# A change to a kernel

A Trainium2 kernel in raw Bass for eight cores. Each change is traced through the code before it is run; then its result is given, and at the end why.

## The inputs

From the reference program:

~~~python
D_MODEL = 1024
BATCH = 4
SEQ = 4096
DEPTH = 1
GRID_W = 64
NA_HEADS = 8
NA_HEAD_DIM = 64
NA_WIDTH = NA_HEADS * NA_HEAD_DIM
NA_WIN_ROWS = 8
NA_WIN_COLS = 16
F_GROUPS = 4
F_GROUP_DIM = 128
F_WIDTH = F_GROUPS * F_GROUP_DIM
MEM_TOKENS = 256
MEM_HEADS = 4
MEM_HEAD_DIM = 128
MEM_WIDTH = MEM_HEADS * MEM_HEAD_DIM
N_BRANCHES = 3
D_FF = 4 * D_MODEL
IN_WIDTH = 3 * NA_WIDTH + F_WIDTH + MEM_WIDTH + N_BRANCHES * D_MODEL
EPS = 1e-6
NEG_INF = -1e30
def setup_inputs(seed: int = 0) -> dict:
    key = jax.random.key(seed)
    ks = jax.random.split(key, 20)
    f32 = jnp.float32
    def w(k, shape, fan_in):
        return jax.random.normal(k, shape, f32) * (fan_in ** -0.5)
    def gain(k, n):
        return 1.0 + 0.02 * jax.random.normal(k, (n,), f32)
    return {
        "x": jax.random.normal(ks[0], (BATCH, SEQ, D_MODEL), f32),
        "mem": jax.random.normal(ks[1], (BATCH, MEM_TOKENS, D_MODEL), f32),
        "norm1_g": gain(ks[2], D_MODEL),
        "w_in": w(ks[3], (D_MODEL, IN_WIDTH), D_MODEL),
        "b_gate": 0.01 * jax.random.normal(ks[4], (N_BRANCHES * D_MODEL,), f32),
        "na_q_g": gain(ks[5], NA_HEAD_DIM),
        "na_k_g": gain(ks[6], NA_HEAD_DIM),
        "na_rpb": 0.1 * jax.random.normal(ks[7], (NA_HEADS, 2 * NA_WIN_ROWS - 1, 2 * NA_WIN_COLS - 1), f32),
        "w_na_o": w(ks[8], (NA_WIDTH, D_MODEL), NA_WIDTH),
        "w_f": w(ks[9], (F_WIDTH, D_MODEL), F_WIDTH),
        "mem_norm_g": gain(ks[10], D_MODEL),
        "w_mem_kv": w(ks[11], (D_MODEL, 2 * MEM_WIDTH), D_MODEL),
        "mem_q_g": gain(ks[12], MEM_HEAD_DIM),
        "mem_k_g": gain(ks[13], MEM_HEAD_DIM),
        "w_mem_o": w(ks[14], (MEM_WIDTH, D_MODEL), MEM_WIDTH),
        "w_out": w(ks[15], (D_MODEL, D_MODEL), D_MODEL),
        "norm2_g": gain(ks[16], D_MODEL),
        "w_ff1": w(ks[17], (D_MODEL, D_FF), D_MODEL),
        "w_ff2": w(ks[18], (D_FF, D_MODEL), D_FF),
    }
~~~

## The kernel

This version passes the check below. Parts that the changes do not touch are left out, as marked.

~~~python
from contextlib import ExitStack
import numpy as np
import ml_dtypes
import concourse.bass as bass
import concourse.mybir as mybir
from concourse.bass_utils import run_bass_kernel_spmd
F32 = mybir.dt.float32
BF16 = mybir.dt.bfloat16
AF = mybir.ActivationFunctionType
ALU = mybir.AluOpType
EPS = 1e-6
NEG = -1e30
D = 1024
# ... lines 14 to 21 left out
V_G1, V_G2, V_GM, V_BG, V_QG, V_KG, V_MQG, V_MKG = 0, 8, 16, 24, 48, 49, 50, 51
NVEC = 64
NBLK = 17
MEM_BLK = 5
def _mixed(*lists):
    return [it for its in zip(*lists) for it in its]
def _tb(kind, tb):
    return [(kind, tb, hp) for hp in range(4)]
# ... lines 30 to 35 left out
NORMED = [i for i, it in enumerate(ITEMS) if it[0] in ("k", "q", "mk")]
UNIT = {i: u for u, i in enumerate(NORMED)}
# ... lines 38 to 52 left out
SB = [0]
for _n in range(64):
    SB.append(SB[-1] + (na_band(_n % 16)[1] + 1) // 2)
SCORE_BANKS, OUT_BANKS = (0, 1, 2, 7), (3, 4)
H0, H1 = slice(0, 64), slice(64, 128)
HT_OFF = 0
R1_OFF = 32768
KT_OFF, VA_OFF, QT_OFF = R1_OFF, R1_OFF + 9216, R1_OFF + 18576
KM_OFF, VM_OFF = R1_OFF + 26768, R1_OFF + 27792
W0 = R1_OFF + 28816
ARENA = W0 + 43008
def build():
# ... lines 65 to 71 left out
    wmq_d = dram("w_mq", [128, 8, 512], F32)
    wg_d = dram("w_gate", [8, 128, 4096], F32)
    w_f = dram("w_f", [512, D], F32)
    w_mem_kv = dram("w_mem_kv", [D, D], F32)
    w_out = dram("w_out", [D, D], F32)
# ... lines 77 to 88 left out
    with st:
        def sb(n, s, d):
            return st.enter_context(nc.sbuf_tensor(n, s, d))
        def sem(n):
            return st.enter_context(nc.semaphore(n))
# ... lines 94 to 99 left out
        vec = sb("vec", [128, NVEC], F32)
# ... lines 101 to 103 left out
        ps = [st.enter_context(nc.psum_tensor("ps%d" % i, [128, 512], F32)) for i in range(8)]
        psb = [p[:].bitcast(BF16) for p in ps]
        ident, blk64, ones, row_dft = cst[:, 0, :], cst[:, 1, :], cst[:, 2, :], cst[:, 3, :]
        HT = reg(HT_OFF, 32768).rearrange("p (k t) -> p k t", k=8)
        KT = reg(KT_OFF, 9216).rearrange("p (h t) -> p h t", h=4)
        Va = reg(VA_OFF, NFR * 520).rearrange("p (f h e) -> p f h e", f=NFR, h=8)
        QT = reg(QT_OFF, 8192).rearrange("p (h t) -> p h t", h=4)
        kmT = reg(KM_OFF, 1024).rearrange("p (h t) -> p h t", h=4)
        vm = reg(VM_OFF, 1024).rearrange("p (c d) -> p c d", c=2)
# ... lines 113 to 127 left out
        nab = [reg(o, 3328).rearrange("p (c q) -> p c q", c=26) for o in (W0 + 26624, W0 + 15616)]
# ... lines 129 to 133 left out
        wmq = reg(QT_OFF, 4096).rearrange("p (k c) -> p k c", k=8)
        mtq = [regf(QT_OFF + 4096 + 1024 * i, 512) for i in range(3)]
        omT = reg(W0 + 8192, 8192).rearrange("p (k t) -> p k t", k=4)
        mqb = [reg(W0 + 24576 + 512 * i, 512) for i in range(2)]
        pt = [reg(W0 + 25600 + 512 * i, 512) for i in range(4)]
        msq = [reg(W0 + 27648 + 512 * i, 512) for i in range(2)]
        mtf = [regf(W0 + 28672 + 1024 * i, 512) for i in range(4)]
        Z = reg(W0 + 16384, 8192).rearrange("p (m t) -> p m t", m=4)
# ... lines 142 to 144 left out
        Wf2 = reg(R1_OFF + 8192, 4096).rearrange("p (m c) -> p m c", m=4)
        wf = reg(R1_OFF + 12288, 4096).rearrange("p (g c) -> p g c", g=4)
        cwf = reg(R1_OFF + 16384, 11 * 128).rearrange("p (n c) -> p n c", n=11)
        wout = reg(R1_OFF + 12288, 8192).rearrange("p (k c) -> p k c", k=8)
        tmpf = [regf(R1_OFF + 20480 + 1024 * i, 512) for i in range(6)]
        mT = upper
        x1 = [regf(W0 + 8192 * ((tb + 3) % 4), 4096).rearrange("p (k t) -> p k t", k=8) for tb in range(4)]
        nsq = [reg(R1_OFF + 8192 + 512 * i, 512) for i in range(4)]
# ... lines 153 to 158 left out
        def h_rows(k, r0, n):
            return HT[:, k, r0 * 64:(r0 + n) * 64]
        d_cst = sem("d_cst")
        d_x = [sem("d_x%d" % i) for i in range(3)]
        d_xa = sem("d_xa")
        d_wqkv = [sem("d_wqkv%d" % i) for i in range(3)]
        d_wkv, d_wu = sem("d_wkv"), sem("d_wu")
        v_vec2, v_one = sem("v_vec2"), sem("v_one")
        a_sq, p_ss, a_ln, a_rs, v_h = sem("a_sq"), sem("p_ss"), sem("a_ln"), sem("a_rs"), sem("v_h")
        p_it, v_it = sem("p_it"), sem("v_it")
        f_sq, f_s, f_ln, f_ex = sem("f_sq"), sem("f_s"), sem("f_ln"), sem("f_ex")
        v_wu, g_qz, v_qz = sem("v_wu"), sem("g_qz"), sem("v_qz")
        d_nab, a_nab = [sem("d_nab%d" % i) for i in range(2)], sem("a_nab")
        p_s, a_e, v_pm, p_o = sem("p_s"), sem("a_e"), sem("v_pm"), sem("p_o")
        v_r, v_on, p_ot, a_ot = sem("v_r"), sem("v_on"), sem("p_ot"), sem("a_ot")
        p_u, v_u, p_x, a_x = sem("p_u"), sem("v_u"), sem("p_x"), sem("a_x")
        d_xo = [sem("d_xo%d" % i) for i in range(4)]
        d_xt, d_tab, p_z, az, vz = sem("d_xt"), sem("d_tab"), sem("p_z"), sem("a_z"), sem("v_z")
        d_wmq, p_mq, v_mq = sem("d_wmq"), sem("p_mq"), sem("v_mq")
# ... lines 178 to 184 stand in the diff
        p_x1, v_x1 = sem("p_x1"), sem("v_x1")
        n_sq, n_s, n_ln, n_rs, v_ht = sem("n_sq"), sem("n_s"), sem("n_ln"), sem("n_rs"), sem("v_ht")
        d_w1, d_w2 = [sem("d_w1_%d" % i) for i in range(2)], [sem("d_w2_%d" % i) for i in range(2)]
# ... lines 188 to 193 stand in the diff
                e.wait_ge(az, 2 * b + (1 if i == 0 else 2))
            else:
                e.wait_ge(vz, 3 * b + i)
        def sync_prog(e):
            e.dma_start(out=cst[:], in_=cst_d).then_inc(d_cst, 16)
            e.dma_start(out=vec[:], in_=vecs_d).then_inc(d_cst, 16)
            e.dma_start(out=xb[0][:, 0:1024], in_=xt_d[0][:, 0:1024]).then_inc(d_xa, 16)
            e.dma_start(out=xb[0][:, 1024:2048], in_=xt_d[0][:, 1024:2048]).then_inc(d_x[0], 16)
            for n in range(1, NBLK):
                if n == 2:
                    e.wait_ge(d_wqkv[2], 16)
                if n >= 3:
                    e.wait_ge(v_h, 8 * (n - 2))
                src = memt_d if n == MEM_BLK else xt_d[h_block(n)]
                e.dma_start(out=xb[n % 3], in_=src).then_inc(d_x[n % 3], 16)
            e.wait_ge(p_it, len(ITEMS))
            e.dma_start(out=ftab, in_=tab_d).then_inc(d_tab, 16)
            for i in range(32):
                e.wait_ge(a_x, i + 1)
# ... lines 213 to 220 left out
            e.dma_start(out=cwf, in_=cwf_d).then_inc(d_cwf, 16)
            def load_x(tb):
                for h in range(2):
                    e.dma_start(out=x1[tb][:, :, h * 256:(h + 1) * 256], in_=xt_d[2 * tb + h].rearrange("p (k t) -> p k t", k=8)).then_inc(d_xr[tb], 16)
            e.wait_ge(v_mo, 16)
# ... lines 226 to 229 left out
            for i in range(32):
                tb, d = i // 8, i % 8
                if d % 2 == 1 and i < 30:
                    e.wait_ge(v_f2, 7 * 32 + i + 1)
                    e.dma_start(out=y[tb, :, d - 1:d + 1, :], in_=x1[tb][:, d - 1:d + 1, :]).then_inc(d_y, 16)
                elif i >= 30:
                    e.wait_ge(v_f2, 7 * 32 + i + 1)
                    e.dma_start(out=y[tb, :, d, :], in_=x1[tb][:, d, :]).then_inc(d_y, 16)
            e.wait_ge(d_y, 17 * 16)
        def gpsimd_prog(e):
# ... lines 240 to 246 left out
            e.wait_ge(p_it, LAST_MEM + 1)
            e.dma_start(out=wuf, in_=wu_d[:, 0:4, :]).then_inc(d_wu, 16)
            e.wait_ge(v_wu, 4)
            e.dma_start(out=wuf, in_=wu_d[:, 4:8, :]).then_inc(d_wu, 16)
            e.wait_ge(v_wu, 8)
            e.dma_start(out=nab[0], in_=nab_d[0]).then_inc(d_nab[0], 16)
            e.wait_ge(p_it, LAST_Q + 1)
            e.memset(qzf[0].bitcast(F32), 0.0).then_inc(g_qz, 1)
            e.wait_ge(p_it, len(ITEMS))
            e.memset(qzf[1].bitcast(F32), 0.0).then_inc(g_qz, 1)
            for hp in range(1, 4):
                if hp == 1:
                    e.wait_ge(v_it, len(ITEMS))
                    e.wait_ge(v_h, 8 * NBLK)
# ... lines 261 to 269 stand in the diff
                e.dma_start(out=wg[dc], in_=wg_d[dc]).then_inc(d_wg[dc], 16)
            for i in range(16):
                e.wait_ge(m_cp, i + 1)
                if i >= 2:
                    e.wait_ge(m_s, i - 1)
                e.tensor_tensor(out=msq[i % 2], in0=mtq[i % 3], in1=mtq[i % 3], op=ALU.mult).then_inc(m_sq, 1)
            e.wait_ge(p_z, 20)
            e.dma_start(out=w1s[0], in_=w1_d[0]).then_inc(d_w1[0], 16)
            e.dma_start(out=w2s[0], in_=w2_d[0]).then_inc(d_w2[0], 16)
            e.wait_ge(p_wf, 8)
            e.dma_start(out=wout, in_=wview(w_out)).then_inc(d_wout, 16)
            for dc in range(2, 8):
                e.wait_ge(p_y, 12 * (dc - 1))
                e.dma_start(out=wg[dc % 2], in_=wg_d[dc]).then_inc(d_wg[dc % 2], 16)
            for grp in range(1, 8):
                s = grp % 2
                if grp == 1:
                    e.wait_ge(p_y, 96)
                    e.wait_ge(d_xr[3], 32)
                else:
                    e.wait_ge(p_f2, 32 * (grp - 1))
                e.dma_start(out=w1s[s], in_=w1_d[grp]).then_inc(d_w1[s], 16)
                e.dma_start(out=w2s[s], in_=w2_d[grp]).then_inc(d_w2[s], 16)
        def wait_bank_read(e, g):
            grp, i = g // 48, g % 48
            if i < 16:
                e.wait_ge(a_rl, 16 * grp + i + 1)
# ... lines 297 to 303 stand in the diff
            def token_sums(n):
                out = ps[7][:, (n % 2) * 256:(n % 2) * 256 + 256]
                if n == 0:
                    e.wait_ge(a_sq, 1)
                else:
                    e.wait_ge(a_sq, n + 2)
                if n >= 1:
                    e.wait_ge(a_ln, n)
                for k in range(8):
                    if n == 0 and k == 4:
                        e.wait_ge(a_sq, 2)
                    ins = e.matmul(out, lhsT=ones, rhs=sq[n % 2][:, k * 256:(k + 1) * 256], start=(k == 0), stop=(k == 7))
                ins.then_inc(p_ss, 1)
            def head_sums(i):
# ... lines 318 to 321 left out
                mat = ones if ITEMS[i][0] == "mk" else blk64
                e.matmul(ps[5 + u % 2][:, :n], lhsT=mat, rhs=hsq[u % 2][:, :n], start=True, stop=True).then_inc(f_s, 1)
            def project(i):
                kind, a, b = it = ITEMS[i]
                n = item_cols(it)
                out = ps[i % 5][:, :n]
# ... lines 328 to 335 left out
                for k in range(8):
                    if i == 0:
                        e.wait_ge(v_h, k + 1)
                    if kind == "v":
                        ins = e.matmul(out, lhsT=h_rows(k, 2 * a, 2), rhs=wqkv[2][:, k, :], start=(k == 0), stop=(k == 7))
                    elif kind == "mk":
                        ins = e.matmul(out, lhsT=wkv[:, k, b * 128:(b + 1) * 128], rhs=hm[:, k, :], start=(k == 0), stop=(k == 7))
                    elif kind == "mv":
                        ins = e.matmul(out, lhsT=hm[:, k, a * 128:(a + 1) * 128], rhs=wkv[:, k, 512:1024], start=(k == 0), stop=(k == 7))
                    else:
                        w = wqkv["qkv".index(kind)][:, k, b * 128:(b + 1) * 128]
                        ins = e.matmul(out, lhsT=w, rhs=h_rows(k, 8 * a, n // 64), start=(k == 0), stop=(k == 7))
                ins.then_inc(p_it, 1)
# ... lines 349 to 357 left out
            def fourier_in(i, half):
                if half == 0 and i >= 2:
                    e.wait_ge(a_x, i - 1)
                for k in range(4 * half, 4 * half + 4):
                    ins = e.matmul(ps[5 + i % 2][:], lhsT=HT[:, k, i:4096:32], rhs=wu[:, k, :], start=(k == 0), stop=(k == 7))
                if half == 1:
                    ins.then_inc(p_u, 1)
            def row_transform(i):
                e.wait_ge(v_u, i + 1)
                e.matmul(ps[5 + i % 2][:], lhsT=row_dft, rhs=Ur[i % 2], start=True, stop=True).then_inc(p_x, 1)
            def scores(n):
                hp, tl = n // 16, n % 16
                b0, nb, voff = na_band(tl)
                if tl == 0:
                    e.wait_ge(v_qz, 2 * hp + 2)
                for j in range(nb):
                    use = SB[n] + j // 2
                    if j % 2 == 0 and use >= 4:
                        e.wait_ge(a_e, use - 3)
                    f = b0 + j
                    ins = e.matmul(ps[SCORE_BANKS[use % 4]][:, (j % 2) * 256:(j % 2) * 256 + 256], lhsT=KT[:, hp, f * 128:(f + 1) * 128],
                                   rhs=qzz[hp % 2][:, tl].rearrange("p h q -> p (h q)"), start=True, stop=True)
                    if j % 2 == 1 or j == nb - 1:
                        ins.then_inc(p_s, 1)
            def outputs(n):
                hp, tl, par = n // 16, n % 16, n % 2
                b0, nb, voff = na_band(tl)
                e.wait_ge(v_pm, n + 1)
                if n >= 2:
                    e.wait_ge(a_ot, n - 1)
                for hh in range(2):
                    for j in range(nb):
                        ins = e.matmul(ps[OUT_BANKS[par]][:, hh * 65:(hh + 1) * 65], lhsT=PTm[n % 3][:, j * 256 + hh * 128:j * 256 + (hh + 1) * 128],
                                       rhs=Va[:, b0 + j, 2 * hp + hh, :], start=(j == 0), stop=(j == nb - 1))
                ins.then_inc(p_o, 1)
            def turn_outputs(n):
                par = n % 2
                e.wait_ge(v_on, n + 1)
# ... lines 396 to 409 stand in the diff
            fourier_in(0, 0)
            fourier_in(0, 1)
            e.wait_ge(v_it, len(ITEMS))
            e.wait_ge(a_ln, NBLK)
            for s in range(68):
                if s < 64:
                    scores(s)
                if 2 <= s < 66:
# ... lines 418 to 441 stand in the diff
                        e.wait_ge(m_ln, u - 1)
                    e.wait_ge(m_sq, u + 1)
                    e.matmul(ps[(2, 7)[u % 2]][:], lhsT=ones, rhs=msq[u % 2], start=True, stop=True).then_inc(m_s, 1)
                if i >= 2:
                    if m >= 1:
                        e.wait_ge(v_mo, m)
# ... lines 448 to 504 stand in the diff
                            else:
                                att = oT if br == 0 else omT
                                ins = e.matmul(py[:], lhsT=wos[s][:, br // 2, k, :], rhs=att[:, k, tsl], start=(k == 0), stop=(k == 3))
                        ins.then_inc(p_y, 1)
            def norm_sums(w):
                tb, d = w // 8, w % 8
                if d == 0 and tb >= 2:
                    e.wait_ge(n_ln, tb - 1)
                elif w == 0:
                    e.wait_ge(a_g, 96)
# ... lines 515 to 521 stand in the diff
                if d == 0:
                    e.wait_ge(v_m, 5 * (29 + tb))
                if w >= 6:
                    e.wait_ge(v_x1, w - 5)
                elif w % 2 == 0:
                    e.wait_ge(a_g, 93 + w // 2)
# ... lines 528 to 534 stand in the diff
            for grp in range(8):
                s = grp % 2
                e.wait_ge(d_w1[s], 16 * (grp // 2 + 1))
                for i in range(16):
                    tb, fc = i // 4, i % 4
                    g = 48 * grp + i
                    if grp == 0:
                        if i % 4 == 0:
                            e.wait_ge(v_ht, 8 * tb + 8)
                        if i < 8:
                            if i in (4, 5):
                                e.wait_ge(n_ln, i - 1)
                            else:
                                e.wait_ge(v_x1, 27 + i if i < 4 else 25 + i)
                    if g >= 8:
                        wait_bank_read(e, g - 8)
                    for k in range(8):
                        ins = e.matmul(ff_bank(g)[:], lhsT=w1s[s][:, k, fc * 128:(fc + 1) * 128], rhs=h2T[:, k, tb * 512:(tb + 1) * 512], start=(k == 0), stop=(k == 7))
                    ins.then_inc(p_f1, 1)
# ... lines 554 to 556 left out
                for i in range(32):
# ... lines 558 to 562 left out
                    for fc in range(4):
                        ins = e.matmul(ff_bank(g)[:], lhsT=w2s[s][:, fc, d * 128:(d + 1) * 128], rhs=aTs[s][:, fc, tb * 512:(tb + 1) * 512], start=(fc == 0), stop=(fc == 3))
                    ins.then_inc(p_f2, 1)
        def scalar_prog(e):
# ... lines 567 to 577 left out
            def token_rstd(n):
# ... lines 579 to 582 left out
                e.activation(out=r, in_=ps[7][:, (n % 2) * 256:(n % 2) * 256 + 256], func=AF.Ln, scale=1.0 / D, bias=EPS).then_inc(a_ln, 1)
                e.wait_ge(a_ln, n + 1)
                e.activation(out=r, in_=r, func=AF.Exp, scale=-0.5).then_inc(a_rs, 1)
            def head_squares(i):
# ... lines 587 to 590 left out
                e.activation(out=hsq[u % 2][:, :n], in_=ps[i % 5][:, :n], func=AF.Square).then_inc(f_sq, 1)
            def head_rstd(i):
# ... lines 593 to 598 left out
                e.activation(out=t, in_=ps[5 + u % 2][:, :n], func=AF.Ln, scale=inv, bias=EPS).then_inc(f_ln, 1)
                e.wait_ge(f_ln, u + 1)
                e.activation(out=t, in_=t, func=AF.Exp, scale=-0.5).then_inc(f_ex, 1)
            token_squares(0)
            token_rstd(0)
            token_squares(1)
            for i in range(len(ITEMS)):
                if i in UNIT:
                    head_squares(i)
                if i - 1 in UNIT:
                    head_rstd(i - 1)
                if i in SUMS_AFTER:
                    n = SUMS_AFTER[i]
                    token_rstd(n)
# ... lines 613 to 622 stand in the diff
                    hp, tl, par = n // 16, n % 16, n % 2
                    e.wait_ge(p_ot, n + 1)
                    e.activation(out=oT[:, hp, tl * 128:(tl + 1) * 128], in_=psb[OUT_BANKS[par]][:, 512:640], func=AF.Copy).then_inc(a_ot, 1)
                if s < 64:
                    n, tl, par = s, s % 16, s % 2
                    b0, nb, voff = na_band(tl)
                    if n >= 2:
                        e.wait_ge(v_pm, n - 1)
                    for bi in range((nb + 1) // 2):
                        use = SB[n] + bi
                        ncol = min(512, (nb - 2 * bi) * 256)
                        e.wait_ge(p_s, use + 1)
                        e.activation(out=PTr[par][:, bi * 512:bi * 512 + ncol], in_=ps[SCORE_BANKS[use % 4]][:, 0:ncol], func=AF.Exp).then_inc(a_e, 1)
                if s % 2 == 1 and s // 2 < 32:
                    i = s // 2
                    e.wait_ge(p_x, i + 1)
# ... lines 639 to 646 stand in the diff
                    if m >= 2:
# ... lines 648 to 654 stand in the diff
                        e.wait_ge(v_mq, u - 1)
                    e.wait_ge(m_s, u + 1)
                    e.activation(out=t1, in_=ps[(2, 7)[u % 2]][:], func=AF.Ln, scale=1.0 / 128, bias=EPS).then_inc(m_ln, 1)
                    e.wait_ge(m_ln, u + 1)
                    e.activation(out=t1, in_=t1, func=AF.Exp, scale=-0.5).then_inc(m_ex, 1)
                if i >= 2:
                    t = mtf[2 + m % 2]
# ... lines 662 to 695 stand in the diff
                tb, d = w // 8, w % 8
                e.wait_ge(v_x1, w + 1)
                if w >= 4:
                    e.wait_ge(n_s, w - 3)
                e.activation(out=nsq[w % 4], in_=x1[tb][:, d, :], func=AF.Square).then_inc(n_sq, 1)
                if d == 3 and tb >= 1:
                    norm_rstd(tb - 1)
            norm_rstd(3)
            for grp in range(8):
                s = grp % 2
                if grp >= 2:
                    e.wait_ge(p_f2, 32 * (grp - 1))
                for i in range(16):
                    tb, fc = i // 4, i % 4
                    n = 16 * grp + i
                    t = tmpf[n % 6]
# ... lines 712 to 717 left out
        def column_copies(op, b, m, bank, np_, kw):
            pr = slice(0, np_ if np_ else 128)
            src = bank[pr, :].rearrange("p (w j) -> p w j", j=16)
            dst = Z[pr, m, :].rearrange("p (w c) -> p w c", c=64)
            if b:
                up = 57 - 8 * b
                for lo in (0, 8):
                    d0 = 8 * b if lo == 0 else up
                    yield op(out=dst[:, :, d0:d0 + 8], in_=src[:, :, lo:lo + 8], **kw)
                return
            yield op(out=dst[:, :, 0:8], in_=src[:, :, 0:8], **kw)
            yield op(out=dst[:, :, 57:64], in_=src[:, :, 8:15], **kw)
            yield op(out=dst[:, :, 32:33], in_=src[:, :, 15:16], **kw)
        def vector_prog(e):
            def token_scale(n):
# ... lines 733 to 735 left out
                for k in range(8):
                    dst = hm[:, k, :] if n == MEM_BLK else HT[:, k, 256 * b:256 * b + 256]
                    e.scalar_tensor_tensor(out=dst, in0=xb[n % 3][:, k * 256:(k + 1) * 256], scalar=vec[:, gcol + k:gcol + k + 1],
                                           in1=rs[n % 2], op0=ALU.mult, op1=ALU.mult).then_inc(v_h, 1)
            def take(i):
                kind, a, b = it = ITEMS[i]
                n = item_cols(it)
                src = ps[i % 5][:, :n]
# ... lines 744 to 747 left out
                if kind == "mv":
                    e.wait_ge(p_it, i + 1)
                    e.tensor_copy(out=vm[:, a, :], in_=src).then_inc(v_it, 1)
# ... lines 751 to 753 left out
                if kind == "mk":
                    dst, gain = kmT[:, b, :], vec[:, V_MKG:V_MKG + 1]
                elif kind == "k":
                    dst, gain = KT[:, b, a * 512:a * 512 + n], vec[:, V_KG:V_KG + 1]
                else:
                    dst, gain = QT[:, b, a * 512:a * 512 + n], vec2[:, 0:1]
                e.scalar_tensor_tensor(out=dst, in0=src, scalar=gain, in1=tf[u % 2][:, :n], op0=ALU.mult, op1=ALU.mult).then_inc(v_it, 1)
            e.memset(Va[:, :, :, 64:65], 1.0).then_inc(v_one, 1)
            e.wait_ge(d_cst, 32)
            e.tensor_scalar(out=vec2[:, 0:1], in0=vec[:, V_QG:V_QG + 1], scalar1=0.125, scalar2=None, op0=ALU.mult).then_inc(v_vec2, 1)
            e.tensor_scalar(out=vec2[:, 1:2], in0=vec[:, V_MQG:V_MQG + 1], scalar1=float(128 ** -0.5), scalar2=None, op0=ALU.mult).then_inc(v_vec2, 1)
            e.wait_ge(v_vec2, 2)
            e.wait_ge(v_one, 1)
            def fold_wu(half):
                e.wait_ge(d_wu, 16 * (half + 1))
                w = wu[:, 4 * half:4 * half + 4, :]
                A, B = wuf[:, :, 0:256], wuf[:, :, 256:512]
                A4, B4 = A.rearrange("p k (g i) -> p k g i", g=4), B.rearrange("p k (g i) -> p k g i", g=4)
                e.tensor_tensor(out=w[:, :, 0:256], in0=A, in1=B, op=ALU.add).then_inc(v_wu, 1)
                e.tensor_tensor(out=w[:, :, 260:512].rearrange("p k (g i) -> p k g i", g=4), in0=A4[:, :, :, 1:64], in1=B4[:, :, :, 1:64], op=ALU.subtract).then_inc(v_wu, 1)
                e.wait_ge(v_wu, 4 * half + 1)
                e.tensor_copy(out=w[:, :, 0:256:64], in_=A[:, :, 0:256:64]).then_inc(v_wu, 1)
                e.tensor_copy(out=w[:, :, 256:260], in_=B[:, :, 0:256:64]).then_inc(v_wu, 1)
            def copy_queries(hp):
                for hh, pr in enumerate((H0, H1)):
                    e.tensor_copy(out=qzz[hp % 2][pr, :, hh, :], in_=QT[pr, hp, :].rearrange("p (t q) -> p t q", t=16)).then_inc(v_qz, 1)
# ... lines 780 to 794 left out
            for s in range(67):
                if s % 2 == 0 and s // 2 < 32:
# ... lines 797 to 799 left out
                        e.wait_ge(p_x, i - 1)
                    e.tensor_copy(out=Ur[i % 2], in_=ps[5 + i % 2][:]).then_inc(v_u, 1)
                if s >= 3:
                    n = s - 3
                    par = n % 2
                    pov = ps[OUT_BANKS[par]][:, 0:130].rearrange("p (h e) -> p h e", h=2)
                    e.wait_ge(p_o, n + 1)
                    e.reciprocal(out=rc[:, 2 * par:2 * par + 2], in_=pov[:, :, 64]).then_inc(v_r, 1)
                    if n >= 2:
                        e.wait_ge(p_ot, n - 1)
                    e.wait_ge(v_r, n + 1)
                    e.tensor_tensor(out=onb[par][:].rearrange("p (h d) -> p h d", h=2), in0=pov[:, :, 0:64],
                                    in1=rc[:, 2 * par:2 * par + 2].unsqueeze(2).to_broadcast([128, 2, 64]), op=ALU.mult).then_inc(v_on, 1)
                if s < 64:
# ... lines 814 to 820 stand in the diff
                    e.tensor_tensor(out=PTm[n % 3][:, 0:nb * 256], in0=PTr[par][:, 0:nb * 256],
                                    in1=nab[hp % 2][:, 2 * voff:2 * (voff + nb), :].rearrange("p c q -> p (c q)"), op=ALU.mult).then_inc(v_pm, 1)
                    if tl == 4 and hp < 3:
                        if hp == 0:
                            e.wait_ge(g_qz, 2)
                        else:
# ... lines 827 to 844 stand in the diff
                    if u >= 2:
# ... lines 846 to 873 stand in the diff
                e.wait_ge(n_rs, tb + 1)
                e.scalar_tensor_tensor(out=h2T[:, d, tb * 512:(tb + 1) * 512], in0=x1[tb][:, d, :], scalar=vec[:, V_G2 + d:V_G2 + d + 1],
                                       in1=nrs[tb % 2], op0=ALU.mult, op1=ALU.mult).then_inc(v_ht, 1)
            for w in range(32):
                tb, d = w // 8, w % 8
# ... lines 879 to 885 stand in the diff
            for d in range(8):
                normed(3, d)
            for grp in range(8):
                for i in range(32):
                    tb, d = i // 8, i % 8
                    g = 48 * grp + 16 + i
                    e.wait_ge(p_f2, 32 * grp + i + 1)
                    if grp >= 1:
                        e.wait_ge(v_f2, 32 * (grp - 1) + i + 1)
                    e.tensor_tensor(out=x1[tb][:, d, :], in0=ff_bank(g)[:], in1=x1[tb][:, d, :], op=ALU.add).then_inc(v_f2, 1)
        with nc.Block() as block:
            @block.tensor
            def _(e):
                tensor_prog(e)
# ... lines 900 to 983 left out
def _vecs(norm1_g, norm2_g, mem_norm_g, b_gate, na_q_g, na_k_g, mem_q_g, mem_k_g):
# ... lines 985 to 988 left out
    v[:, V_BG:V_BG + 24] = np.asarray(b_gate, np.float32).reshape(24, 128).T
# ... lines 990 to 996 left out
def make_in_maps(x, mem, norm1_g, w_in, b_gate, na_q_g, na_k_g, na_rpb, w_na_o, w_f,
# ... lines 998 to 1004 left out
    for dc in range(8):
        sl = slice(dc * 128, (dc + 1) * 128)
        gates = [_chunks(w_in[:, 2560 + br * 1024:2560 + (br + 1) * 1024])[:, :, sl].reshape(128, 1024) for br in range(3)]
        w_gate[dc] = np.concatenate(gates + [na_o[:, :, sl].reshape(128, 512), mem_o[:, :, sl].reshape(128, 512)], axis=1)
# ... lines 1009 to 1021 left out
    for c in range(8):
        b, hf = c // 2, c % 2
        xg = x[b].reshape(64, 64, 8, 128)[_grid_rows(hf)]
        m = dict(shared, **halves[hf])
# ... lines 1026 to 1030 left out
def kernel(**inputs):
# ... lines 1032 to 1036 left out
    out = np.zeros((4, SEQ, D), np.float32)
    for c in range(8):
        b, hf = c // 2, c % 2
        own = np.asarray(res.results[c]["y"]).transpose(0, 3, 2, 1).reshape(32, 64, D)
        out[b].reshape(64, 64, D)[_grid_rows(hf)[:32]] = own
    return out
~~~

## The check

Each version is built for the chip and then run in the instruction-level simulator with its race detector on. The run must end, and the outputs must be finite and agree with the reference within bounds. A version can fail by a data race, a semaphore race, a deadlock, NaN or inf, wrong values, a read of memory that it has not written, or a refusal by the build. The simulator fills memory that was never written with NaN and refuses most reads of bytes that still belong to an earlier tile.

## Change 1, to the kernel above

~~~diff
--- before.py
+++ after.py
@@ -178,7 +178,7 @@
         m_cp, m_sq, m_s, m_ln, m_ex = sem("m_cp"), sem("m_sq"), sem("m_s"), sem("m_ln"), sem("m_ex")
         p_ms, a_me, p_mo, p_md = sem("p_ms"), sem("a_me"), sem("p_mo"), sem("p_md")
         a_ml, a_mx, v_mo = sem("a_ml"), sem("a_mx"), sem("v_mo")
-        d_wf, d_cwf, p_wf, a_wf = sem("d_wf"), sem("d_cwf"), sem("p_wf"), sem("a_wf")
+        d_wf, d_cwf, p_wf, v_wf = sem("d_wf"), sem("d_cwf"), sem("p_wf"), sem("v_wf")
         d_wg, d_wout = [sem("d_wg%d" % i) for i in range(2)], sem("d_wout")
         p_g, p_y, a_g, v_m = sem("p_g"), sem("p_y"), sem("a_g"), sem("v_m")
         d_xr = [sem("d_xr%d" % i) for i in range(4)]
@@ -188,6 +188,11 @@
         p_f1, a_rl, a_at, p_f2, v_f2, d_y = sem("p_f1"), sem("a_rl"), sem("a_at"), sem("p_f2"), sem("v_f2"), sem("d_y")
         FOLD = {0: [(0, 0), (1, 1)], 1: [(2, 2), (3, 3)], 2: [(0, 4), (1, 5), (2, 6), (3, 7)], 3: [(1, 8), (2, 9), (3, 10)]}
         ZUSE = [(0, 0, "a"), (1, 0, "v"), (2, 64, "v"), (2, 0, "v"), (3, 64, "a")]
+        def z_bank(q):
+            return ps[(q + 5) % 8]
+        BR = (0, 2, 1)
+        def gate_banks(idx):
+            return ps[(2 * idx + 1) % 8], ps[(2 * idx + 2) % 8]
         def z_taken(e, q):
             b, i = q // 5, q % 5
             if ZUSE[i][2] == "a":
@@ -261,9 +266,8 @@
                 else:
                     e.wait_ge(v_pm, 16 * (hp - 1))
                 e.dma_start(out=nab[hp % 2], in_=nab_d[hp]).then_inc(d_nab[hp % 2], 16)
-                if hp == 2:
-                    e.wait_ge(v_qz, 8)
-                    e.dma_start(out=wmq, in_=wmq_d).then_inc(d_wmq, 16)
+            e.wait_ge(v_qz, 8)
+            e.dma_start(out=wmq, in_=wmq_d).then_inc(d_wmq, 16)
             e.wait_ge(p_o, 64)
             e.dma_start(out=wf, in_=w_f.rearrange("(g p) c -> p g c", p=128)).then_inc(d_wf, 16)
             for dc in range(2):
@@ -297,7 +301,11 @@
             else:
                 e.wait_ge(v_f2, 32 * grp + i - 16 + 1)
         def ff_bank(g):
-            return ps[(g + 2) % 8]
+            return ps[(g + 3) % 8]
+        def out_bank(w):
+            return ps[1 + w % 6]
+        def sums_bank(tb):
+            return ps[(7, 0)[tb % 2]]
         def merged_mul(idx):
             return (idx // 3) * 5 + (1, 2, 4)[idx % 3]
         def tensor_prog(e):
@@ -396,14 +404,26 @@
                 e.transpose(out=psb[OUT_BANKS[par]][:, 512:640], in_=onb[par][:], identity=ident).then_inc(p_ot, 1)
             def query_projection(i):
                 h, tb = i // 4, i % 4
-                if i == 0:
-                    e.wait_ge(a_e, SB[64])
+                if i < 2:
+                    e.wait_ge(a_x, 31 + i)
                     e.wait_ge(d_wmq, 16)
-                if i >= 2:
+                else:
                     e.wait_ge(m_cp, i - 1)
                 for k in range(8):
-                    ins = e.matmul(ps[i % 2][:], lhsT=wmq[:, k, h * 128:(h + 1) * 128], rhs=h_rows(k, 8 * tb, 8), start=(k == 0), stop=(k == 7))
+                    ins = e.matmul(ps[5 + i % 2][:], lhsT=wmq[:, k, h * 128:(h + 1) * 128], rhs=h_rows(k, 8 * tb, 8), start=(k == 0), stop=(k == 7))
                 ins.then_inc(p_mq, 1)
+            def fold_wf(q):
+                m, half = q // 2, q % 2
+                if q == 0:
+                    e.wait_ge(d_wf, 16)
+                    e.wait_ge(d_cwf, 16)
+                if q < 2:
+                    e.wait_ge(m_cp, 15 + q)
+                else:
+                    e.wait_ge(v_wf, q - 1)
+                for n, (g, i) in enumerate(FOLD[m]):
+                    ins = e.matmul(ps[5 + q % 2][:], lhsT=cwf[:, i, :], rhs=wf[:, g, half * 512:(half + 1) * 512], start=(n == 0), stop=(n == len(FOLD[m]) - 1))
+                ins.then_inc(p_wf, 1)
             e.wait_ge(f_ln, NU1)
             e.wait_ge(v_h, 8 * NBLK)
             e.wait_ge(v_wu, 8)
@@ -418,24 +438,28 @@
                     outputs(s - 2)
                 if s < 62:
                     fourier_in((s + 2) // 2, s % 2)
-                if s in (64, 65):
-                    query_projection(s - 64)
+                if s in (62, 64):
+                    query_projection((s - 62) // 2)
                 if 3 <= s < 67:
                     turn_outputs(s - 3)
                 if s % 2 == 0 and s // 2 < 32:
                     row_transform(s // 2)
+            e.wait_ge(a_e, SB[64])
             e.wait_ge(a_ot, 64)
             e.wait_ge(a_x, 32)
             for i in range(18):
-                if 2 <= i < 16:
-                    query_projection(i)
                 m, h = i - 2, (i - 2) // 4
                 if i >= 2:
                     e.wait_ge(v_mq, m + 1)
                     if m >= 1:
                         e.wait_ge(a_me, 2 * m)
                     for c in range(2):
-                        e.matmul(ps[3 + c][:], lhsT=kmT[:, h, c * 128:(c + 1) * 128], rhs=mqb[m % 2], start=True, stop=True).then_inc(p_ms, 1)
+                        e.matmul(ps[c][:], lhsT=kmT[:, h, c * 128:(c + 1) * 128], rhs=mqb[m % 2], start=True, stop=True).then_inc(p_ms, 1)
+                if 2 <= i < 16:
+                    query_projection(i)
+                if i >= 16:
+                    for q in range(4 * (i - 16), 4 * (i - 16) + 4):
+                        fold_wf(q)
                 if 1 <= i < 17:
                     u = i - 1
                     if u >= 2:
@@ -448,57 +472,55 @@
                         e.wait_ge(a_ml, m)
                     for c in range(2):
                         e.wait_ge(a_me, 2 * m + c + 1)
-                        ins = e.matmul(ps[5][:], lhsT=vm[:, c, h * 128:(h + 1) * 128], rhs=pt[(2 * m + c) % 4], start=(c == 0), stop=(c == 1))
+                        ins = e.matmul(ps[3][:], lhsT=vm[:, c, h * 128:(h + 1) * 128], rhs=pt[(2 * m + c) % 4], start=(c == 0), stop=(c == 1))
                     ins.then_inc(p_mo, 1)
                     for c in range(2):
-                        ins = e.matmul(ps[6][:], lhsT=ones, rhs=pt[(2 * m + c) % 4], start=(c == 0), stop=(c == 1))
+                        ins = e.matmul(ps[4][:], lhsT=ones, rhs=pt[(2 * m + c) % 4], start=(c == 0), stop=(c == 1))
                     ins.then_inc(p_md, 1)
             e.wait_ge(d_tab, 16)
             e.wait_ge(d_xt, 32)
             for q in range(20):
                 b, (m, c0, _) = q // 5, ZUSE[q % 5]
                 if q == 0:
-                    e.wait_ge(m_cp, 16)
+                    e.wait_ge(v_wf, 8)
+                elif q == 2:
                     e.wait_ge(m_ln, 16)
                 elif q == 3:
                     e.wait_ge(a_me, 32)
-                elif q == 5:
+                elif q == 6:
                     e.wait_ge(v_mo, 16)
-                elif q == 6:
+                elif q == 7:
                     e.wait_ge(a_ml, 16)
                 if q >= 8:
                     z_taken(e, q - 8)
-                pos = ps[q % 8][:].rearrange("p (w j) -> p w j", j=16)
+                pos = z_bank(q)[:].rearrange("p (w j) -> p w j", j=16)
                 for jj in range(8):
                     out = pos[:, :, jj:16 - jj:15 - 2 * jj].rearrange("p w h -> p h w")
                     ins = e.matmul(out, lhsT=XT[:, 2 * b + jj // 4, jj % 4, m * 128:(m + 1) * 128],
                                    rhs=ftab[:, 8 * b + jj, c0:c0 + 64].rearrange("p (h w) -> p h w", h=2), start=True, stop=True)
                 ins.then_inc(p_z, 1)
-            e.wait_ge(d_wf, 16)
-            e.wait_ge(d_cwf, 16)
-            for q in range(8):
-                m, half = q // 2, q % 2
-                z_taken(e, 12 + q)
-                for n, (g, i) in enumerate(FOLD[m]):
-                    ins = e.matmul(ps[(12 + q) % 8][:], lhsT=cwf[:, i, :], rhs=wf[:, g, half * 512:(half + 1) * 512], start=(n == 0), stop=(n == len(FOLD[m]) - 1))
-                ins.then_inc(p_wf, 1)
             for dc in range(8):
                 s = dc % 2
                 e.wait_ge(d_wg[s], 16 * (dc // 2 + 1))
                 for tb in range(4):
                     tsl = slice(tb * 512, (tb + 1) * 512)
-                    for br in range(3):
-                        idx = (dc * 4 + tb) * 3 + br
-                        pg, py = ps[2 * idx % 8], ps[(2 * idx + 1) % 8]
+                    for pos, br in enumerate(BR):
+                        idx = (dc * 4 + tb) * 3 + pos
+                        pg, py = gate_banks(idx)
                         if idx >= 4:
                             e.wait_ge(a_g, idx - 3)
                         else:
-                            e.wait_ge(a_wf, 8)
+                            z_taken(e, 12 + 2 * idx)
                         for k in range(8):
                             ins = e.matmul(pg[:], lhsT=gws[s][:, br, k, :], rhs=h_rows(k, 8 * tb, 8), start=(k == 0), stop=(k == 7))
                         ins.then_inc(p_g, 1)
                         if idx >= 4:
                             e.wait_ge(v_m, merged_mul(idx - 4))
+                        else:
+                            z_taken(e, 13 + 2 * idx)
+                        if idx == 2:
+                            z_taken(e, 18)
+                            z_taken(e, 19)
                         for k in range(4):
                             if br == 1:
                                 ins = e.matmul(py[:], lhsT=Wf2[:, k, dc * 128:(dc + 1) * 128], rhs=Z[:, k, tsl], start=(k == 0), stop=(k == 3))
@@ -515,7 +537,7 @@
                 elif w == 8:
                     e.wait_ge(v_m, 160)
                 e.wait_ge(n_sq, w + 1)
-                e.matmul(ps[6 + tb % 2][:], lhsT=ones, rhs=nsq[w % 4], start=(d == 0), stop=(d == 7)).then_inc(n_s, 1)
+                e.matmul(sums_bank(tb)[:], lhsT=ones, rhs=nsq[w % 4], start=(d == 0), stop=(d == 7)).then_inc(n_s, 1)
             e.wait_ge(d_wout, 16)
             for w in range(32):
                 tb, d = w // 8, w % 8
@@ -528,7 +550,7 @@
                 else:
                     e.wait_ge(v_m, merged_mul(92 + w // 2))
                 for k in range(8):
-                    ins = e.matmul(ps[w % 6][:], lhsT=wout[:, k, d * 128:(d + 1) * 128], rhs=mT[:, k, tb * 512:(tb + 1) * 512], start=(k == 0), stop=(k == 7))
+                    ins = e.matmul(out_bank(w)[:], lhsT=wout[:, k, d * 128:(d + 1) * 128], rhs=mT[:, k, tb * 512:(tb + 1) * 512], start=(k == 0), stop=(k == 7))
                 ins.then_inc(p_x1, 1)
                 if w >= 2:
                     norm_sums(w - 2)
@@ -613,10 +635,13 @@
                     if n + 1 < NBLK:
                         token_squares(n + 1)
             head_rstd(len(ITEMS) - 1)
-            def bias_exp(hp):
-                e.wait_ge(d_nab[hp % 2], 16 * (hp // 2 + 1))
-                e.activation(out=nab[hp % 2], in_=nab[hp % 2], func=AF.Exp).then_inc(a_nab, 1)
-            bias_exp(0)
+            def bias_exp(hp, piece):
+                if piece == 0:
+                    e.wait_ge(d_nab[hp % 2], 16 * (hp // 2 + 1))
+                c = slice(*((0, 7), (7, 14), (14, 20), (20, 26))[piece])
+                e.activation(out=nab[hp % 2][:, c, :], in_=nab[hp % 2][:, c, :], func=AF.Exp).then_inc(a_nab, 1)
+            for piece in range(4):
+                bias_exp(0, piece)
             for s in range(68):
                 if s >= 4:
                     n = s - 4
@@ -639,8 +664,8 @@
                     if i >= 4:
                         e.wait_ge(d_xo[i % 4], 32 * (i // 4))
                     e.activation(out=Xr[i % 4], in_=ps[5 + i % 2][:], func=AF.Copy).then_inc(a_x, 1)
-                if s in (8, 28, 44):
-                    bias_exp({8: 1, 28: 2, 44: 3}[s])
+                if s // 16 < 3 and s % 16 >= 12:
+                    bias_exp(s // 16 + 1, s % 16 - 12)
             for i in range(1, 18):
                 m, u = i - 2, i - 1
                 if i >= 2:
@@ -648,7 +673,7 @@
                         e.wait_ge(p_md, m - 1)
                     for c in range(2):
                         e.wait_ge(p_ms, 2 * m + c + 1)
-                        e.activation(out=pt[(2 * m + c) % 4], in_=ps[3 + c][:], func=AF.Exp).then_inc(a_me, 1)
+                        e.activation(out=pt[(2 * m + c) % 4], in_=ps[c][:], func=AF.Exp).then_inc(a_me, 1)
                 if i < 17:
                     t1 = mtf[u % 2]
                     if u >= 2:
@@ -662,34 +687,30 @@
                     if m >= 2:
                         e.wait_ge(v_mo, m - 1)
                     e.wait_ge(p_md, m + 1)
-                    e.activation(out=t, in_=ps[6][:], func=AF.Ln).then_inc(a_ml, 1)
+                    e.activation(out=t, in_=ps[4][:], func=AF.Ln).then_inc(a_ml, 1)
                     e.wait_ge(a_ml, m + 1)
                     e.activation(out=t, in_=t, func=AF.Exp, scale=-1.0).then_inc(a_mx, 1)
             for b in range(4):
                 for i, m in ((0, 0), (4, 3)):
                     q = 5 * b + i
                     e.wait_ge(p_z, q + 1)
-                    for ins in column_copies(e.activation, b, m, ps[q % 8], 0, dict(func=AF.Copy)):
+                    for ins in column_copies(e.activation, b, m, z_bank(q), 0, dict(func=AF.Copy)):
                         pass
                     ins.then_inc(az, 1)
-            for q in range(8):
-                m, half = q // 2, q % 2
-                e.wait_ge(p_wf, q + 1)
-                e.activation(out=Wf2[:, m, half * 512:(half + 1) * 512], in_=ps[(12 + q) % 8][:], func=AF.Copy).then_inc(a_wf, 1)
             for idx in range(96):
-                setn, br = idx // 3, idx % 3
+                setn, pos = idx // 3, idx % 3
                 dc = setn // 4
-                bcol = V_BG + br * 8 + dc
+                bcol = V_BG + BR[pos] * 8 + dc
                 if setn >= 2:
                     e.wait_ge(v_m, 5 * (setn - 1))
                 e.wait_ge(p_g, idx + 1)
-                e.activation(out=tmpf[3 * (setn % 2) + br], in_=ps[2 * idx % 8][:], func=AF.Sigmoid, bias=vec[:, bcol:bcol + 1]).then_inc(a_g, 1)
+                e.activation(out=tmpf[3 * (setn % 2) + pos], in_=gate_banks(idx)[0][:], func=AF.Sigmoid, bias=vec[:, bcol:bcol + 1]).then_inc(a_g, 1)
             def norm_rstd(tb):
                 r = nrs[tb % 2]
                 if tb >= 2:
                     e.wait_ge(v_ht, 8 * (tb - 1))
                 e.wait_ge(n_s, 8 * tb + 8)
-                e.activation(out=r, in_=ps[6 + tb % 2][:], func=AF.Ln, scale=1.0 / D, bias=EPS).then_inc(n_ln, 1)
+                e.activation(out=r, in_=sums_bank(tb)[:], func=AF.Ln, scale=1.0 / D, bias=EPS).then_inc(n_ln, 1)
                 e.wait_ge(n_ln, tb + 1)
                 e.activation(out=r, in_=r, func=AF.Exp, scale=-0.5).then_inc(n_rs, 1)
             for w in range(32):
@@ -814,7 +835,7 @@
                     n, hp, tl, par = s, s // 16, s % 16, s % 2
                     b0, nb, voff = na_band(tl)
                     if tl == 0:
-                        e.wait_ge(a_nab, hp + 1)
+                        e.wait_ge(a_nab, 4 * hp + 4)
                     e.wait_ge(a_e, SB[n + 1])
                     if n >= 3:
                         e.wait_ge(p_o, n - 2)
@@ -827,18 +848,18 @@
                             e.wait_ge(p_s, SB[16 * hp])
                         copy_queries(hp + 1)
             for i in range(19):
+                if i >= 3:
+                    m = i - 3
+                    h, tb = m // 4, m % 4
+                    e.wait_ge(p_mo, m + 1)
+                    e.wait_ge(a_mx, m + 1)
+                    e.tensor_tensor(out=omT[:, h, tb * 512:(tb + 1) * 512], in0=ps[3][:], in1=mtf[2 + m % 2], op=ALU.mult).then_inc(v_mo, 1)
                 if i < 16:
                     e.wait_ge(p_mq, i + 1)
                     if i >= 3:
                         e.wait_ge(m_sq, i - 2)
                         e.wait_ge(v_mq, i - 2)
-                    e.tensor_copy(out=mtq[i % 3], in_=ps[i % 2][:]).then_inc(m_cp, 1)
-                if i >= 3:
-                    m = i - 3
-                    h, tb = m // 4, m % 4
-                    e.wait_ge(p_mo, m + 1)
-                    e.wait_ge(a_mx, m + 1)
-                    e.tensor_tensor(out=omT[:, h, tb * 512:(tb + 1) * 512], in0=ps[5][:], in1=mtf[2 + m % 2], op=ALU.mult).then_inc(v_mo, 1)
+                    e.tensor_copy(out=mtq[i % 3], in_=ps[5 + i % 2][:]).then_inc(m_cp, 1)
                 if 1 <= i < 17:
                     u = i - 1
                     e.wait_ge(m_ex, u + 1)
@@ -846,28 +867,33 @@
                         e.wait_ge(p_ms, 2 * (u - 1))
                     e.wait_ge(m_cp, u + 1)
                     e.scalar_tensor_tensor(out=mqb[u % 2], in0=mtq[u % 3], scalar=vec2[:, 1:2], in1=mtf[u % 2], op0=ALU.mult, op1=ALU.mult).then_inc(v_mq, 1)
+                if 16 <= i < 18:
+                    for q in range(4 * (i - 16), 4 * (i - 16) + 4):
+                        m, half = q // 2, q % 2
+                        e.wait_ge(p_wf, q + 1)
+                        e.tensor_copy(out=Wf2[:, m, half * 512:(half + 1) * 512], in_=ps[5 + q % 2][:]).then_inc(v_wf, 1)
             for b in range(4):
                 for i, m, np_ in ((1, 1, 0), (2, 2, 0), (3, 2, 4)):
                     q = 5 * b + i
                     e.wait_ge(p_z, q + 1)
                     if i == 3:
                         e.wait_ge(vz, 3 * b + 2)
-                    for ins in column_copies(e.tensor_copy, b, m, ps[q % 8], np_, {}):
+                    for ins in column_copies(e.tensor_copy, b, m, z_bank(q), np_, {}):
                         pass
                     ins.then_inc(vz, 1)
             done = 0
             for idx in range(96):
-                setn, br = idx // 3, idx % 3
+                setn, pos = idx // 3, idx % 3
                 dc, tb = setn // 4, setn % 4
-                acc, sg = tmpf[3 * (setn % 2)], tmpf[3 * (setn % 2) + br]
+                acc, sg = tmpf[3 * (setn % 2)], tmpf[3 * (setn % 2) + pos]
                 e.wait_ge(a_g, idx + 1)
                 e.wait_ge(p_y, idx + 1)
-                e.tensor_tensor(out=sg, in0=sg, in1=ps[(2 * idx + 1) % 8][:], op=ALU.mult).then_inc(v_m, 1)
+                e.tensor_tensor(out=sg, in0=sg, in1=gate_banks(idx)[1][:], op=ALU.mult).then_inc(v_m, 1)
                 done += 1
-                if br == 0:
+                if pos == 0:
                     continue
                 e.wait_ge(v_m, done)
-                dst = acc if br == 1 else mT[:, dc, tb * 512:(tb + 1) * 512]
+                dst = acc if pos == 1 else mT[:, dc, tb * 512:(tb + 1) * 512]
                 e.tensor_tensor(out=dst, in0=acc, in1=sg, op=ALU.add).then_inc(v_m, 1)
                 done += 1
             def normed(tb, d):
@@ -879,7 +905,7 @@
                 if d == 0:
                     e.wait_ge(d_xr[tb], 32)
                 e.wait_ge(p_x1, w + 1)
-                e.tensor_tensor(out=x1[tb][:, d, :], in0=ps[w % 6][:], in1=x1[tb][:, d, :], op=ALU.add).then_inc(v_x1, 1)
+                e.tensor_tensor(out=x1[tb][:, d, :], in0=out_bank(w)[:], in1=x1[tb][:, d, :], op=ALU.add).then_inc(v_x1, 1)
                 if tb >= 1 and d >= 4:
                     normed(tb - 1, 2 * d - 8)
                     normed(tb - 1, 2 * d - 7)
~~~

### Trace

1. The diff, hunk by hunk:
 - Semaphores: `a_wf` becomes `v_wf`.
 - Bank helpers: `z_bank(q)=(q+5)%8`, `gate_banks` = (2idx+1)%8 and (2idx+2)%8, `BR=(0,2,1)`, `ff_bank` +3, `out_bank` 1+w%6, `sums_bank` 7/0.
 - gpsimd: the `wmq` load moves behind the last `nab` load.
 - Tensor: `query_projection` uses banks 5/6 with waits on `a_x` and `m_cp`. `fold_wf` is new, in banks 5/6, with waits on `m_cp` and `v_wf`. Queries 0 and 1 move to s=62 and 64. Memory scores move to banks 0/1, memory outputs to 3, denominators to 4. Folds run at i=16 and 17. The Z waits are renumbered, the old fold block goes, the gate loop is reordered.
 - Scalar: `bias_exp` is cut into four pieces, the banks are renamed, the `Wf2` copies go.
 - Vector: `a_nab` threshold 4hp+4, `v_mo` before `m_cp`, `Wf2` copies at i=16 and 17, gate positions, `out_bank`.

2. `wmq` load. It waits `v_qz >= 8`, so all eight `copy_queries` reads of `QT` are complete. `QT` has 8192 columns, `wmq` takes 0..4095 and `mtq` starts at 4096. The load now also follows the hp=3 wait `v_pm >= 32`, reached around s=31. The consumer waits `d_wmq`. Closed.

3. Does query 0 at s=62 collide in bank 5? Bank 5 holds Fourier steps of even i, the last being i=30. `wait_ge(a_x, 31 + 0)` means Xr copy 30 has read bank 5. That copy sits in scalar s=61 and needs `p_x >= 31` from `row_transform(30)` at tensor s=60, plus `turn_outputs(57)` at s=60 and `scores(61)`. All precede tensor s=62. Query 1 at s=64 waits `a_x >= 32`, made in scalar s=63 from `row_transform(31)` at tensor s=62, and bank 6 is then free. No cycle and no collision.

4. `bias_exp` pieces. Column groups (0,7),(7,14),(14,20),(20,26) cover all 26. For hp=1 they run at s=12..15, four increments each, so `a_nab` is 4, 8, 12, 16 and `4*hp+4` matches. For hp=2, nab[0] is refilled after `v_pm >= 16`, and piece 0 at s=28 waits `d_nab[0] >= 32`. Later pieces follow that wait on the same queue. Closed.

5. Banks at entry to the memory loop. Score banks 0,1,2,7 are released by `wait_ge(a_e, SB[64])`, output banks 3,4 by `a_ot >= 64` (which follows the vector reads through `v_on` and `p_ot`), and 5/6 as in step 3. The loop uses 0/1 for scores, 2/7 for sums, 3/4 for outputs, 5/6 for queries: disjoint. Rewrites of 0/1 wait `a_me 2m`, of 3 `v_mo m`, of 4 `a_ml m`.

6. Middle trip, i=5. Tensor: scores m=3 wait `v_mq 4` (vector i=4); query 5 waits `m_cp 4` (vector i=3); sums u=4 wait `m_sq 5`, from gpsimd after `m_cp 5` (vector i=4); outputs m=3 wait `v_mo 3` (vector i=5, first item, needing `p_mo 3` from tensor i=4) and `a_ml 3` (scalar i=4). Vector i=5 then waits `p_mq 6` (query 5, already issued) and `m_ex 5` (scalar i=5, from sums u=4). The reordering of `v_mo` ahead of `m_cp` helps here. This trip advances.

7. Last trips, with the fold. Tensor i=16: scores m=14; then
 `if i >= 16: for q in range(4 * (i - 16), 4 * (i - 16) + 4): fold_wf(q)`, thus q=0,1,2,3; only then `if 1 <= i < 17: u = i - 1`, the sums for u=15 that perform `then_inc(m_s, 1)` for the sixteenth time.
 q=0 waits `m_cp 15` and q=1 waits `m_cp 16`: vector i=14 and 15, fine. q=2 executes `e.wait_ge(v_wf, q - 1)`, so `v_wf >= 1`. Who gives that first increment, and when?

8. The only increment of `v_wf` is in vector's `tensor_copy(out=Wf2[...]).then_inc(v_wf, 1)` under `if 16 <= i < 18`, placed after the `1 <= i < 17` block. At i=16 that earlier block has u=15 and executes `e.wait_ge(m_ex, u + 1)`, that is `m_ex >= 16`. The wait sits on the vector's in-order queue, ahead of the copy of fold 0.

9. Who makes `m_ex` reach 16? Scalar at i=16, u=15: it executes `e.wait_ge(m_s, u + 1)`, `m_s >= 16`, then Ln and Exp with `then_inc(m_ex, 1)`. One increment per u gives 15 from u=0..14, so the sixteenth is needed. Could `m_s` be 16 already? It increases once per sums matmul, u=0..15; after tensor i=15 (u=14) it is 15. The sixteenth comes from tensor i=16, behind `fold_wf(3)` in program order.

10. Can the tensor queue pass the blocked fold? The Trainium skill's TensorE page says matmuls stay in program order and only the weight load may be pulled ahead. The semaphore wait at q=2 therefore holds the sums for u=15. The chain closes: tensor waits `v_wf 1`; vector waits `m_ex 16`; scalar waits `m_s 16`; tensor would give it after that wait. No timing alters it, since each of the three is a program position.

11. Is everything before that point reached? Vector i=16 begins with `v_mo` for m=13, needing `p_mo 14` (tensor i=15) and `a_mx 14` (scalar i=15): met. Scalar i=16 first exponentiates m=14, whose `p_ms` 29 and 30 come from tensor i=16 before the folds: met. Fold 0 waits `d_wf` (gpsimd after `p_o 64`) and `d_cwf` (sync, with its preceding waits left out). If the latter stalled, the result would be a hang too.

12. Remaining places, briefly. In the gates, `BR` and `pos` agree between bias column, weights and temporaries, and pos 2 takes br=1, which needs Z and waits `z_taken` 18 and 19. For idx<4 the banks 1..8 mod 8 match `z_bank(12..19)` = 1,2,...,0 in order. `sums_bank` 7/0 and `out_bank` 1..6 are disjoint. These lie beyond the stall.

13. Weighing. The early moves (queries at s=62/64, `wmq`, `bias_exp`) are ordered by printed waits, so no earlier race appears. The cycle of steps 7 to 10 occurs on every schedule at memory step 16. The forecast is that the run stops there with tensor, vector and scalar waiting on one another.

Verdict before the run: it deadlocks (chance of passing: 3 in 100).

### Result

The version deadlocked.

~~~text
DeadlockException: Deadlock detected!
simulate(): machine quiescent with 5 timeline(s) still parked — deadlock:
  Core 0: PE waits for DVE, DVE waits for ACT, ACT waits for PE.
  Core 0: PE is stuck at I-3095 (EventSemaphore, just before kernel.py:425): v_wf (Sem168) is 0 and must be >= 1. DVE I-11008 (TensorCopy, kernel.py:874) would add 1, but comes 5 instructions after I-11003, where DVE is stuck; 7 more instructions would add to it.
  Core 0: DVE is stuck at I-11003 (EventSemaphore, just before kernel.py:869): m_ex (Sem157) is 15 and must be >= 16. ACT I-8860 (Activation, kernel.py:684) would add 1, but comes 3 instructions after I-8857, where ACT is stuck.
  Core 0: ACT is stuck at I-8857 (EventSemaphore, just before kernel.py:682): m_s (Sem155) is 15 and must be >= 16. PE I-3103 (Matmult, kernel.py:468) would add 1, but comes 8 instructions after I-3095, where PE is stuck.
  Core 0: SP is stuck at I-12617 (EventSemaphore, just before kernel.py:229): v_mo (Sem164) is 14 and must be >= 16. DVE I-11017 (TensorTensor, kernel.py:856) would add 1, but comes 14 instructions after I-11003, where DVE is stuck; 1 more instruction would add to it.
  Core 0: PL is stuck at I-12434 (EventSemaphore, just before kernel.py:281): p_z (Sem147) is 0 and must be >= 20. PE I-3152 (Matmult, kernel.py:499) would add 1, but comes 57 instructions after I-3095, where PE is stuck; 19 more instructions would add to it.
~~~

## Trying a fix

Steps 7 to 10 found it: PE holds at v_wf 0 of 1, DVE at m_ex 15 of 16, ACT at m_s 15 of 16. The repair must issue the sums of u=15 before fold_wf(2) waits; the SP and PL waits only follow from this cycle.

~~~diff
--- before.py
+++ after.py
@@ -458,7 +458,4 @@
                 if 2 <= i < 16:
                     query_projection(i)
-                if i >= 16:
-                    for q in range(4 * (i - 16), 4 * (i - 16) + 4):
-                        fold_wf(q)
                 if 1 <= i < 17:
                     u = i - 1
@@ -467,4 +464,7 @@
                     e.wait_ge(m_sq, u + 1)
                     e.matmul(ps[(2, 7)[u % 2]][:], lhsT=ones, rhs=msq[u % 2], start=True, stop=True).then_inc(m_s, 1)
+                if i >= 16:
+                    for q in range(4 * (i - 16), 4 * (i - 16) + 4):
+                        fold_wf(q)
                 if i >= 2:
                     if m >= 1:
~~~

The sixteenth m_s now precedes the folds, so ACT gives m_ex 16 and DVE reaches the Wf2 copies. At i=17, fold 6 needs v_wf 5; DVE needs only p_mo 15 and a_mx 15 before copy 4, both fed by trip 16. Banks 5 and 6 keep their m_cp and v_wf waits. The renumbered Z, gate and ff banks recount correctly. The left-out load_x waits, which meet the new gate order, are the main remaining risk. Chance of passing: 89 in 100.

The patched version passed the check.

The patched version passes, so the ring is gone and the check found no second fault behind it; it was not run on a chip. The patch cures the fault and keeps the folds in the memory loop; at trip 16 they now follow the last sums. "The repair must issue the sums" is too strong: Vector's copies of folds 0 and 1 ahead of `e.wait_ge(m_ex, u + 1)` would also serve. "DVE needs only p_mo 15 and a_mx 15" omits `e.wait_ge(p_wf, q + 1)`, met by fold 4. The guess about the left-out `load_x` waits did no harm.

## Why change 1 failed

The deciding rule is program order on each queue, with the Trainium skill's "TensorE: Matmul & The Clock Gate": matmuls stay in program order and only weight loads are pulled ahead. Before the change the folds stood after the whole memory loop and the Z products, and ScalarE copied them after its own memory trips, so no fold stood ahead of a sums matmul. A chip would hang too, since these are plain semaphore waits; not run there.

The trace in hindsight. The forecast was right, and the deciding steps 7 to 10 hold. Step 11 left `d_cwf` open because the sync lines before that load are left out. The first result settles it: PE passed both load waits and stopped at `v_wf`, and SP stands later, at its wait for `v_mo`. Step 12 concerns code past the stall, which the failing run did not reach; the patched version ran through it and passed, and its gate banks 1 to 7 and 0 do match `z_bank(12)` to `z_bank(19)`.

To carry over. When work that waits on its own consumer is moved into a software-pipelined loop, take each such wait and follow that consumer's earlier waits on its queue back to see whether one needs an instruction issued after that wait.
